# A change to a kernel

A Trainium2 kernel in Tile. Each change is traced through the code before it is run; then its result is given, and at the end why.

## The inputs

From the reference program:

~~~python
D_MODEL = 1024
BATCH = 1
SEQ = 512
DEPTH = 2
GRID_W = 64
CTX_LEN = 256
ALPHA = (2 * DEPTH) ** 0.25
BETA = (8 * DEPTH) ** -0.25
LN_EPS = 1e-6
D_FF = ((math.ceil(8 * D_MODEL / 3) + 255) // 256) * 256
RWKV_HEAD = 64
D_A = 3 * D_MODEL // 4
H_A = D_A // RWKV_HEAD
DECAY_LORA = 64
ICL_LORA = 64
GATE_LORA = 128
GN_EPS = 64e-5
D_B = D_MODEL - D_A
POOL_WINDOWS = (2, 4, 8, 16)
POOL_GROUP = D_B // len(POOL_WINDOWS)
C_RW = 3 * D_A + 2 * DECAY_LORA + 2 * ICL_LORA + GATE_LORA
D_IN_EVEN = C_RW + D_B
NA_HEAD = 64
H_C = D_MODEL // NA_HEAD
NA_KH = 8
NA_KW = 16
N_EVEN = (DEPTH + 1) // 2
N_ODD = DEPTH // 2
kernel_name = 'rwkv7_pool_natten_hybrid_dit'
_drawn_inputs = setup_inputs
def setup_inputs(seed: int = 0) -> dict:
    key = jax.random.key(seed)
    ks = jax.random.split(key, 32)
    D = D_MODEL
    f32 = jnp.float32
    def n(k, shape, s):
        return jax.random.normal(k, shape, f32) * s
    return {
        'x': n(ks[0], (BATCH, SEQ, D), 1.0),
        'c': n(ks[1], (BATCH, D), 1.0),
        'ctx': n(ks[2], (BATCH, CTX_LEN, D), 1.0),
        'c_ctx': n(ks[3], (D,), 1.0),
        'ada_w': n(ks[4], (DEPTH, D, 6 * D), 0.5 * D ** -0.5),
        'ada_b': n(ks[5], (DEPTH, 6 * D), 0.02),
        'ln_g': 1.0 + n(ks[6], (DEPTH, 2, D), 0.05),
        'ln_b': n(ks[7], (DEPTH, 2, D), 0.02),
        'ffn_w1': n(ks[8], (DEPTH, D, D_FF), D ** -0.5),
        'ffn_w3': n(ks[9], (DEPTH, D, D_FF), D ** -0.5),
        'ffn_w2': n(ks[10], (DEPTH, D_FF, D), BETA * D_FF ** -0.5),
        'ev_w_in': n(ks[11], (N_EVEN, D, D_IN_EVEN), D ** -0.5),
        'ev_shift_mu': jax.random.uniform(ks[12], (N_EVEN, 2, C_RW), f32, 0.0, 0.5),
        'ev_w0': jax.random.uniform(ks[13], (N_EVEN, 2, D_A), f32, -6.5, -1.5),
        'ev_w2': n(ks[14], (N_EVEN, 2, DECAY_LORA, D_A), 0.5 * DECAY_LORA ** -0.5),
        'ev_a0': n(ks[15], (N_EVEN, 2, D_A), 0.1),
        'ev_a2': n(ks[16], (N_EVEN, 2, ICL_LORA, D_A), 0.5 * ICL_LORA ** -0.5),
        'ev_g2': n(ks[17], (N_EVEN, GATE_LORA, D_A), GATE_LORA ** -0.5),
        'ev_k_k': 0.85 + n(ks[18], (N_EVEN, D_A), 0.05),
        'ev_k_a': 1.0 + n(ks[19], (N_EVEN, D_A), 0.05),
        'ev_r_k': n(ks[20], (N_EVEN, H_A, RWKV_HEAD), 0.1),
        'ev_lnx_g': 1.0 + n(ks[21], (N_EVEN, D_A), 0.05),
        'ev_lnx_b': n(ks[22], (N_EVEN, D_A), 0.02),
        'ev_pool_w': n(ks[23], (N_EVEN, len(POOL_WINDOWS), POOL_GROUP, POOL_GROUP), POOL_GROUP ** -0.5),
        'ev_pool_scale': 1.0 + n(ks[24], (N_EVEN, D_B), 0.1),
        'ev_w_out': n(ks[25], (N_EVEN, D, D), BETA * D ** -0.5),
        'od_w_in': n(ks[26], (N_ODD, D, 3 * D), D ** -0.5),
        'od_rpb': n(ks[27], (N_ODD, H_C, 2 * NA_KH - 1, 2 * NA_KW - 1), 0.05),
        'od_w_out': n(ks[28], (N_ODD, D, D), BETA * D ** -0.5),
    }
def setup_inputs(seed=0):
    import zlib
    import numpy as np
    out = dict(_drawn_inputs(seed))
    spreads = {}
    factors = {'ctx': 3.487,
     'ada_b': 5.532,
     'ev_w2': 8.0,
     'ev_a0': 8.0,
     'ev_a2': 7.004,
     'ev_k_k': 22.896,
     'ev_k_a': 8.0,
     'ev_r_k': 3.707,
     'ev_lnx_g': 28.449,
     'ev_lnx_b': 64.0,
     'ev_pool_scale': 8.0,
     'od_rpb': 64.0}
    for name, (base, spread) in spreads.items():
        noise = np.random.default_rng([zlib.crc32(name.encode()), seed]).standard_normal(out[name].shape)
        drawn = base * np.exp(spread * noise) if base else spread * noise
        out[name] = __import__('jax').numpy.asarray(drawn.astype(out[name].dtype))
    for name, factor in factors.items():
        out[name] = (out[name] * factor).astype(out[name].dtype)
    return out
~~~

## The kernel

This version passes the check below. Parts that the changes do not touch are left out, as marked.

~~~python
from contextlib import ExitStack, contextmanager, nullcontext
from itertools import islice
from types import SimpleNamespace
import numpy as np
import concourse.bass as bass
import concourse.tile as tile
from concourse import mybir
F32 = mybir.dt.float32
F32R = mybir.dt.float32r
AF = mybir.ActivationFunctionType
ALU = mybir.AluOpType
AX = mybir.AxisListType
PSUM = bass.MemoryType.PSUM
P = 128
NX_, NT_, NS_, NAR_, NA1_, NR_, NY_ = 2, 5, 4, 1, 4, 3, 4
ND_, NK_, NBK_, NGO_, NAW_ = 6, 3, 2, 3, 3
ADA0 = 12
POOL_LO = 1
SETS = 9 * "0123"
STAGES = (
    "cl", "c0", "c1 C0", "c2 C1", "cp", "c3 C2 p9", "c4 C3 p9", "m4", "c5 C4 p9", "free", "m4", "C5 p9 ll", "s14 p18 a20 l0", "s14 p27 a32 l1 L0 l2", "s14 q27 a20 L1 l3 L2", "l4 L3 l5 L4 lp", "gend", "L5", "end",
)
CBG, CAHEAD, CEV, LBG, LAHEAD, LEV_ = 1, 8, 1, 0, 0, 9
CWR_, CWL_ = 3, 3
LATL, KEYL = 9, 0
REST = 1
POOL_S = 0
LEV = dict(c=1, C=2, p=0, s=0, q=1, m=4, a=5, l=5, L=5, X=2)
MIX = (0, 1, 2, 3, 6, 7, 4, 5)
D = 1024
KD = 8
TL, TC = 512, 256
T = TL + TC
NC = T // 64
FF = 22
NP = 6
ALPHA = 4.0 ** 0.25
LN_EPS = 1e-6
GN_EPS = 64e-5
DEC = float(np.exp(-0.5)) * 0.5
V_MU0, V_MU1, V_W0, V_A0, V_KK, V_KA, V_RK, V_LG, V_LB, V_PS, V_AB, V_C = 0, 21, 42, 54, 66, 72, 78, 84, 90, 96, 98, 194
V_NG, V_NB = 210, 242
V_N = 274
C_ID, C_BO, C_BO2, C_SEL, C_KS, C_A12, C_AI, C_MU, C_N = 0, 128, 256, 258, 260, 516, 644, 708, 712
def pieces():
    return ((0, TC, 1), (TC, TL, 0))
def strided(t, dims, offset=0):
    return bass.AP(t.tensor, t.offset + offset, [t.ap[0], *dims])
def chained(*gens):
    for g in gens:
        yield from g
class Kernel:
    def __init__(self, ctx, tc, a, out):
        self.ctx, self.tc, self.nc, self.a, self.out = ctx, tc, tc.nc, a, out
        self.now = 0
        self.ps = {}
        self.const = ctx.enter_context(tc.tile_pool(name="const", bufs=1))
        self.wp = ctx.enter_context(tc.tile_pool(name="wp", bufs=2))
    @contextmanager
    def level(self, level):
        tc, old = self.tc, self.now
        tc.cur_priority += (level - old) * 1000000
        self.now = level
        yield
        tc.cur_priority -= (level - old) * 1000000
        self.now = old
    def bank(self, tag, shape=None):
        t = self.ps[tag].tile([P, 512], F32, name=tag, tag=tag, bufs=self.banks[tag])
        if shape is None:
            return t
        n = int(np.prod(shape))
        names = "abcd"[: len(shape)]
        return t[:, :n].rearrange(
            "p (%s) -> p %s" % (" ".join(names), " ".join(names)), **dict(zip(names, shape))
        )
    def split(self, raw, shape, tag="w", bufs=2, pool=None):
        pool = pool or self.split_pool
        hi = pool.tile(shape, F32R, name=tag + "hi", tag=tag + "hi", bufs=bufs)
        lo = pool.tile(shape, F32R, name=tag + "lo", tag=tag + "lo", bufs=bufs)
        self.nc.scalar.copy(out=hi, in_=raw)
        (self.nc.gpsimd if POOL_LO else self.nc.vector).tensor_tensor(out=lo, in0=raw, in1=hi, op=ALU.subtract)
        return hi, lo
    def weight(self, src, shape):
        raw = self.wp.tile(shape, F32, name="wraw", tag="wraw", bufs=3)
        self.nc.sync.dma_start(out=raw, in_=src)
        return self.split(raw, shape, bufs=2)
    def mm3(self, ps, l, r, first, last, after=None):
        (lh, ll), (rh, rl) = l, r
        mm = self.nc.tensor.matmul
        with self.tc.issue_after(after.ins) if after else nullcontext():
            mm(ps, lhsT=lh, rhs=rh, start=first, stop=False)
        mm(ps, lhsT=lh, rhs=rl, start=False, stop=False)
        self.last = mm(ps, lhsT=ll, rhs=rh, start=False, stop=last)
    def setup(self):
        nc, a = self.nc, self.a
        vec = self.const.tile([P, V_N], F32, name="vec")
        nc.sync.dma_start(out=vec, in_=a.vec)
        cst = self.const.tile([P, C_N], F32, name="cst")
        nc.scalar.dma_start(out=cst, in_=a.cst)
        self.vec, self.cst = vec, cst
        self.ident = cst[:, C_ID:C_ID + 128]
        nh = self.const.tile([P, 16], F32, name="nh")
        nc.vector.memset(nh, -0.5)
        self.nhalf = nh
        self.zero = self.const.tile([P, 256], mybir.dt.bfloat16, name="zero")
        nc.vector.memset(self.zero, 0.0)
        cs = self.const.tile([P, KD, 32], F32, name="cs")
        nc.vector.memset(cs, 0.0)
        cv = vec[:, V_C:V_C + 16].rearrange("p (k i) -> p k i", i=2)
        th = self.const.tile([P, KD, 2], F32, name="th")
# ... lines 111 to 113 left out
        self.cs = cs
        self.modT = self.const.tile([P, 2, 48, 2], F32, name="modT")
# ... lines 116 to 118 left out
        om = self.const.tile([P, 21], F32, name="om")
# ... lines 120 to 122 left out
        hw = self.const.tile([P, 24], F32, name="hw")
        nc.vector.tensor_scalar(out=hw, in0=vec[:, V_W0:V_W0 + 24], scalar1=0.5, scalar2=None, op0=ALU.mult)
        self.hw0, self.ha0 = hw[:, 0:12], hw[:, 12:24]
        hk = self.const.tile([P, 12], F32, name="hk")
# ... lines 127 to 130 left out
    def ada_loads(self, groups, new):
        for layer, g in groups:
            for k in range(KD):
                w = new()
                self.nc.sync.dma_start(out=w, in_=self.a.ada_w[layer, g, :, k, :])
                yield w
# ... lines 137 to 164 left out
    def mod(self, layer, which, k, stream):
        return self.modT[:, layer, which * 8 + k, stream:stream + 1]
    def modulate(self, h, st, pools):
        nc, a = self.nc, self.a
        off, n, _ = pieces()[1 - st]
        nk, parts = KD // len(pools), []
        h[1 - st] = lambda k: tuple(x[:, k % nk, :] for x in parts[k // nk])
        for k in range(KD):
            if k % nk == 0:
                parts.append([pools[k // nk]().tile([P, nk, n], F32R, name=s) for s in ("hhi", "hlo")])
# ... lines 175 to 182 left out
            yield 1
    def project(self, h, src, piece, done):
        off, n, st = piece
        with self.level(self.now - 1):
            w = [self.weight(src[:, 4 * i:4 * i + 4, :], [P, 4, P]) for i in range(2)]
        t = self.bank("g", (n,))
        for k in range(KD):
            wk = tuple(x[:, k % 4, :] for x in w[k // 4])
            self.mm3(t, wk, h[1 - st](k), k == 0, k == KD - 1)
            yield n / T
        with self.level(self.now - 1):
            done(t)
    def shift_mix(self, ft, out):
        nc, v, n = self.nc, self.vec, out.shape[1]
        def done(p):
            nc.scalar.activation(out=out, in_=p, func=AF.Copy, scale=self.om[:, ft:ft + 1])
            for mu, o, i in ((V_MU0, 1, 0), (V_MU1, 0, 1)):
                dst = out[:, o:o + n - 1]
                nc.vector.scalar_tensor_tensor(
                    out=dst, in0=p[:, i:i + n - 1], scalar=v[:, mu + ft:mu + ft + 1], in1=dst, op0=ALU.mult, op1=ALU.add
                )
        return done
    def layer0_mix(self):
# ... lines 206 to 212 left out
        self.pt_d, self.bk_d = groups("pt", [2, P, 4, 65]), groups("bk", [2, P, 2, 4, 64])
# ... lines 214 to 218 left out
        pool = lambda st, name, **kw: st.enter_context(tc.tile_pool(name=name, bufs=1, **kw))
        psum = lambda st, name, tags, side="left": st.enter_context(self.psum(name, tags, side))
        C = [Job(self, p, 0) for p in range(0, NP, 2)]
        L = []
# ... lines 223 to 226 left out
        self.banks = {"g": 2, "k": 1, "w": 2, "c": 1, "S": 1, "y": 1, "s": 1, "v": 2}
        self.right = ExitStack()
        both, first = ExitStack(), ExitStack()
# ... lines 230 to 239 left out
        self.S0 = rp.tile([P, NP, 2, 64], F32, name="S0")
        self.PL = rp.tile([P, NP, NC, 2], F32, name="PL")
        rm = self.rm = fk.tile([P, 4, 65], mybir.dt.bfloat16, name="rm")
        nc.vector.memset(rm, 1.0)
        nc.vector.memset(rm[:, :, 0:1], 0.0)
        with self.level(1):
            z = rp.tile([P, 512], F32, name="z", tag="x", bufs=NX_)
# ... lines 247 to 251 left out
        wslot = lambda: self.wp.tile([P, 512], F32, name="wraw", tag="wraw", bufs=3)
        def new(sets):
            slots = iter(99 * [(n, t) for t in ("lh", "lh", "tok") for n in sets])
            def tile():
                n, t = next(slots)
                return self.sets[n].tile([P, 512], F32, name="aw", tag=t, bufs=4 if t == "lh" else 2)
            return tile
        for _ in self.adas([(0, g) for g in range(4)], lambda: self.bank("g"), new("0123"), 16, wslot):
# ... lines 260 to 263 left out
        for _ in self.modulate(h, 1, [lambda: self.lp[1]]):
# ... lines 265 to 267 left out
        later = chained(*(j.prep() for j in L[:1]))
# ... lines 269 to 317 left out
        for _ in L[NP - 1].readouts():
            pass
        both.close()
    def loras(self, h, piece):
        nc, a = self.nc, self.a
        for i in range(3):
            t = self.lora[piece[2]][i] = self.lp[piece[2]].tile([P, piece[1]], F32, name="lora", tag="lora", bufs=3)
            yield from self.project(h, a.w_in[18 + i], piece, self.shift_mix(18 + i, t))
            if i == 0:
                nc.scalar.activation(out=t, in_=t, func=AF.Tanh)
            if i == 2:
                nc.scalar.activation(out=t, in_=t, func=AF.Tanh, scale=0.5)
                nc.vector.tensor_scalar(out=t, in0=t, scalar1=0.5, scalar2=0.5, op0=ALU.mult, op1=ALU.add)
    def keys(self, p, groups):
        nc, a, V, fp = self.nc, self.a, self.nc.vector, self.fk
        tile = lambda nm, l=64: fp.tile([P, 4, l], F32, name=nm, tag="de", bufs=ND_)
        flat = lambda t: t.rearrange("p c l -> p (c l)")
        tt = lambda o, x, y, op=ALU.mult: V.tensor_tensor(out=o, in0=x, in1=y, op=op)
        lw = fp.tile([P, 3, 128], F32, name="lw", tag="lw", bufs=1)
        nc.sync.dma_start(out=lw, in_=a.lora[p])
        for g in groups:
            low = [by_group(l, g) for l in zip(*self.lora)]
            k, kk, r = (fp.tile([P, 4, 64], F32, name=n, tag="kr", bufs=NK_) for n in ("k", "kk", "r"))
# ... lines 341 to 343 left out
            for d in range(2):
# ... lines 345 to 350 left out
                q, bk = tile("q", 65), fp.tile([P, 2, 4, 64], F32, name="bk", tag="bkd", bufs=NBK_)
# ... lines 352 to 385 left out
    def go(self, name, n=T):
        return self.fp.tile([P, n], F32, name=name, tag="go", bufs=NGO_)
    def gemm(self, h, p, piece):
        nc, a, cst, V = self.nc, self.a, self.cst, self.nc.vector
# ... lines 390 to 392 left out
        def project(ft, name):
            t = self.go(name, n)
            yield from self.project(h, a.w_in[ft], piece, self.shift_mix(ft, t))
            nc.sync.dma_start(out=self.rkv_d[ft][st], in_=t)
            return t
# ... lines 398 to 402 left out
        with self.level(self.now - 1):
# ... lines 404 to 406 left out
            nr = self.rp.tile([P, 2 * nt], F32, name="nr", tag="nr", bufs=2)
# ... lines 408 to 420 left out
    def pools(self, h, piece):
        for g in range(2):
            yield from self.project(h, self.a.w_in[21 + g], piece, self.pool_tile(g, piece))
    def at(self, level, gen):
        while True:
            with self.level(level):
                c = next(gen, None)
            if c is None:
                return
            yield c
    def emit(self, *parts):
        live = [[level, iter(g), n, 0.0] for level, g, n in parts if n]
        while live:
            e = min(live, key=lambda e: e[3] / e[2])
            with self.level(e[0]):
                c = next(e[1], None)
            if c is None:
                live.remove(e)
            else:
                e[3] += c
    @contextmanager
    def psum(self, name, tags, side="left"):
        with self.tc.tile_pool(name=name, bufs=1, space=PSUM, side=side) as ps:
            for t in tags:
                self.ps[t] = ps
            yield
    def pool_tile(self, g, piece):
        nc, a, vec = self.nc, self.a, self.vec
        V = nc.vector
        off, n, _ = piece
        pooled = self.go("pooled", n)
        nc.sync.dma_start(out=pooled, in_=a.inv_count[g][:, off:off + n])
        pw = self.rp.tile([P, 64], F32, name="pw", tag="pw", bufs=1)
        nc.sync.dma_start(out=pw, in_=a.pool_w[g])
        def done(ps):
            W = n + 16
# ... lines 457 to 475 left out
            for h in range(2):
                rows = slice(64 * h, 64 * h + 64)
                nc.tensor.matmul(pp[rows, :], lhsT=pw[rows, :], rhs=pooled[rows, :], start=True, stop=True)
            nc.scalar.activation(out=b[0][:, 0:n], in_=pp, func=AF.Copy, scale=vec[:, V_PS + g:V_PS + g + 1])
            for i in range(n // 256):
                nc.gpsimd.dma_start(out=self.mix_d[6 + g][off // 256 + i], in_=b[0][:, 256 * i:256 * i + 256])
        return done
    def norm_constants(self):
        nc, cp = self.nc, self.const
        self.ones = cp.tile([P, P], F32, name="ones")
        nc.vector.memset(self.ones, 1.0 / D)
        lng, lnb = (self.vec[:, v:v + 32].rearrange("p (w k) -> p w k", k=KD) for v in (V_NG, V_NB))
        self.ab = cp.tile([P, 4, 2, KD], F32, name="ab")
        for i, v in enumerate((lng, lnb)):
            nc.vector.tensor_scalar(out=self.ab[:, :, i], in0=v, scalar1=ALPHA, scalar2=None, op0=ALU.mult)
        self.lng, self.lnb = lng, lnb
        self.AB = cp.tile([P, 3, 2, KD, 2], F32, name="AB")
    def join_norm(self, i):
        V = self.nc.vector
        layer, sh = ((0, 3), (1, 0), (1, 3))[i]
        m = lambda w: self.modT[:, layer, 8 * w:8 * w + 8, :]
        wide = lambda t: t.unsqueeze(2).broadcast_to([P, KD, 2])
        A, B = self.AB[:, i, 0], self.AB[:, i, 1]
        V.tensor_tensor(out=A, in0=m(sh + 1), in1=wide(self.lng[:, i]), op=ALU.mult)
        V.tensor_tensor(out=B, in0=m(sh + 1), in1=wide(self.lnb[:, i]), op=ALU.mult)
        V.tensor_tensor(out=B, in0=B, in1=m(sh), op=ALU.add)
    def context(self, wide, pool):
        f = self.cx = Flow(self, pool, "c", 0, TC, 1, "s", CBG, wide=wide, slots=dict(t=3, ln=4, f=2, wraw=CWR_, whi=3, wlo=CWL_))
        f.load()
        f.mix()
        self.join_norm(0)
        for part in (f.mixer_out(0, self.a.w_out, MIX), f.ffn(0, pool, 5, 6)):
            for _ in part:
                pass
    def context_keys(self, pool, after):
        nc, a, f = self.nc, self.a, self.cx
        self.kc = []
        f.lo = nc.vector
        yield from f.normed(1)
        for m in range(KD):
            kc = tuple(pool.tile([P, TC], F32R, name="kc%s%d" % (s, m)) for s in ("hi", "lo"))
            ps = f.bank()
            yield from f.column(ps, a.wk[m], KD, f.act, after=after)
            nc.scalar.copy(out=kc[0], in_=ps)
            nc.vector.tensor_tensor(out=kc[1], in0=ps, in1=kc[0], op=ALU.subtract)
            self.kc.append(kc)
        self.vc = pool.tile([P, 2, D], F32, name="vc")
        yield from self.value_tiles(f, lambda t, cs: self.vc[:, t, cs], lambda: self.bank("v"))
    def value_tiles(self, f, dst, bank):
        nc, a = self.nc, self.a
        for half in range(2):
            cs = slice(512 * half, 512 * half + 512)
            banks = [bank() for _ in range(f.n // P)]
            for k in range(KD):
                w = f.weight(a.wv[k, :, cs], [P, 512])
                for t, b in enumerate(banks):
                    self.mm3(b, tuple(x[:, k, P * t:P * t + P] for x in f.h), w, k == 0, k == KD - 1)
                    yield 1
            for t, b in enumerate(banks):
                (nc.vector.tensor_copy if t % 2 else nc.scalar.copy)(out=dst(t, cs), in_=b)
    def values(self, ap, f):
        nc = self.nc
        v = ap.tile([P, 4, D], F32, name="v")
        vs = ap.tile([P, 3, D], F32, name="vs")
        yield from self.value_tiles(f, lambda t, cs: v[:, t, cs], lambda: self.next_bank())
        for t in range(3):
            nc.sync.dma_start(out=vs[0:64, t, :], in_=v[64:128, t, :])
            nc.sync.dma_start(out=vs[64:128, t, :], in_=v[0:64, t + 1, :])
        self.v = v, vs
    def next_bank(self):
        self.turn += 1
        return self.bank("yw"[self.turn % 2])
    def queries(self, ap, f, m):
        nc, a = self.nc, self.a
        V = nc.vector
        new = lambda nm, n: [ap.tile([P, n], F32R, name=nm + s, tag=nm + s, bufs=2) for s in ("hi", "lo")]
        q, k = self.qk[m] = new("q", TL), new("k", TL)
        for j, src in enumerate((a.wq, a.wk)):
            ps = self.bank("w", (TL,))
            yield from f.column(ps, src[m], KD, f.act)
            if j:
                nc.scalar.copy(out=k[0], in_=ps)
                V.tensor_tensor(out=k[1], in0=ps, in1=k[0], op=ALU.subtract)
            else:
                nc.scalar.mul(out=q[0], in_=ps, mul=0.125)
                V.scalar_tensor_tensor(out=q[1], in0=ps, scalar=0.125, in1=q[0], op0=ALU.mult, op1=ALU.subtract)
    def attention(self, ap, f, m, o):
        nc, a = self.nc, self.a
        V, mm = nc.vector, nc.tensor.matmul
        v, vs = self.v
        (q, k), kc, vc = self.qk[m], self.kc[m], self.vc
        bm = []
        for j in range(2):
            run = ap.tile([P, 272], F32, name="run", tag="run", bufs=2)
            for hf in range(2):
                off = 16 + (2 * m + j) * 480 + 8 * hf
                src = bass.AP(a.rpb.tensor, a.rpb.offset + off, [[32, 8], [1, 8], [1, 272]])
                nc.sync.dma_start(out=run[64 * hf:64 * hf + 64, :], in_=src)
            b = ap.tile([P, 3, 256], F32, name="bm", tag="bm", bufs=3)
            for ty in range(3):
                nc.gpsimd.tensor_tensor(out=b[:, ty], in0=run[:, 8 * ty:8 * ty + 256], in1=self.mask[:, ty], op=ALU.add)
            bm.append(b)
        po = self.bank("s", (4, P))
        for cb in range(4):
            ty = (0, 1, 1, 2)[cb]
            gs = (0, 1, 3, 4)[cb]
            sT = [None] * 2
            for j in range(2):
                hd = slice(64 * j, 64 * j + 64)
                ps = self.bank("y")
                lq = tuple(x[hd, cb * P:cb * P + P] for x in q)
                self.mm3(ps[:, 0:256], lq, tuple(x[hd, 64 * gs:64 * gs + 256] for x in k), True, True)
                self.mm3(ps[:, 256:512], lq, tuple(x[hd, :] for x in kc), True, True)
                loc = ps[:, 0:256].rearrange("p (g r c) -> p g r c", g=4, r=8)
                V.tensor_tensor(
                    out=loc, in0=loc, in1=bm[j][:, ty, ::-1].rearrange("p (r g c) -> p g r c", g=4, r=8), op=ALU.add
                )
                mx = ap.tile([P, 2], F32, name="mx", tag="mx", bufs=4)
                V.tensor_reduce(out=mx[:, 0:1], in_=ps, axis=AX.X, op=ALU.max, negate=True)
                s = f.tmp("s")
                nc.scalar.activation(out=s, in_=ps, func=AF.Exp, bias=mx[:, 0:1], accum_out=mx[:, 1:2])
                V.reciprocal(out=mx[:, 1:2], in_=mx[:, 1:2])
                nc.gpsimd.tensor_scalar(out=s, in0=s, scalar1=mx[:, 1:2], scalar2=0.0, op0=ALU.mult, op1=ALU.add)
                pt = self.bank("v", (4, P))
                for i in range(4):
                    nc.tensor.transpose(out=pt[:, i, :], in_=s[:, i * P:i * P + P], identity=self.ident)
                sT[j] = f.tmp("sT", "ln").rearrange("p (i t) -> p i t", i=4)
                nc.scalar.copy(out=sT[j], in_=pt)
                yield 1
            for i in range(4):
                for j in range(2):
                    if i < 2:
                        src = v[:, gs // 2 + i] if gs % 2 == 0 else vs[:, gs // 2 + i]
                    else:
                        src = vc[:, i - 2]
                    hc = slice((2 * m + j) * 64, (2 * m + j) * 64 + 64)
                    mm(po[64 * j:64 * j + 64, cb, :], lhsT=src[:, hc], rhs=sT[j][:, i, :], start=i == 0, stop=i == 3)
            if cb % 2:
                cs = slice(P * cb - P, P * cb + P)
                done = po[:, cb - 1:cb + 1].rearrange("p c t -> p (c t)")
                if m < KD - 1:
                    nc.scalar.copy(out=o[:, m, cs], in_=done)
                else:
                    hi, lo = f.act(m)
                    nc.scalar.copy(out=hi[:, cs], in_=done)
                    V.tensor_tensor(out=lo[:, cs], in0=done, in1=hi[:, cs], op=ALU.subtract)
    def mixed(self, f, o):
        for k in range(KD - 1):
            hi, lo = f.act(k)
            self.nc.scalar.copy(out=hi, in_=o[:, k, :])
            self.nc.vector.tensor_tensor(out=lo, in0=o[:, k, :], in1=hi, op=ALU.subtract)
            yield 1
    def latents(self, right):
        nc, a, tc, ctx = self.nc, self.a, self.tc, self.ctx
        self.turn = 0
        pool = lambda st, name, side="left": st.enter_context(tc.tile_pool(name=name, bufs=1, side=side))
        kv = pool(ctx, "kv")
        psl = self.psum("psl", "y")
        self.banks["y"] = 3
        ctx.enter_context(psl)
        f = Flow(self, pool(ctx, "lp"), "l", TC, TL, 0, "ywywy", LBG, dict(t=3, ln=4, f=2, whi=3, wlo=3))
        f.load()
        f.mix()
        run = lambda g: [None for _ in g]
        with self.level(LATL):
            run(f.mixer_out(0, a.w_out, MIX))
        with ExitStack() as st:
            gp = pool(st, "gp")
            new = lambda: gp.tile([P, 512], F32, name="aw", tag="aw", bufs=NAW_)
            md = lambda: gp.tile([P, 512], F32, name="md", tag="aw", bufs=NAW_)
            self.emit((LATL, f.ffn(0, gp, 4, 5), 528), (LATL, self.adas([(1, g) for g in range(12)], lambda: self.bank("v"), new, NAW_ - 1, md), 150))
            last = self.last
            self.join_norm(1)
            self.join_norm(2)
            with self.level(KEYL):
                run(self.context_keys(kv, last))
            run(f.normed(1))
        right.close()
        with ExitStack() as st:
            ap = pool(st, "ap")
            self.mask = ap.tile([P, 3, 256], F32, name="mask")
            nc.scalar.dma_start(out=self.mask, in_=a.mask)
            self.qk = [None] * KD
            o = ap.tile([P, KD, TL], F32, name="o")
            run(self.values(ap, f))
            run(self.queries(ap, f, 0))
            for m in range(KD):
                parts = [(0, self.attention(ap, f, m, o), 8)]
                if m + 1 < KD:
                    parts.append((0, self.queries(ap, f, m + 1), 16))
                else:
                    parts.append((0, self.mixed(f, o), 7))
                self.emit(*parts)
        run(f.mixer_out(2, a.w_out1))
        run(f.ffn(1, pool(ctx, "gp1"), 11, 16))
        run(f.normed(3, True))
    def run(self):
        self.setup()
        self.layer0_mix()
        self.latents(self.right)
class Flow:
    def __init__(self, kern, pool, prefix, off, n, stream, banks, bg, slots, wide=None):
        self.K, self.nc, self.pool, self.prefix = kern, kern.nc, pool, prefix
        self.ahead, self.ev = (CAHEAD, CEV) if stream else (LAHEAD, LEV_)
        self.off, self.n, self.stream, self.banks, self.bg = off, n, stream, banks, bg
        self.slots, self.turn, self.halves = slots, 0, []
        self.lo = kern.nc.gpsimd if stream else kern.nc.vector
        wide = self.wide = wide or pool
        self.xz = wide.tile([P, KD, n], F32, name=prefix + "xz")
        self.h = tuple(wide.tile([P, KD, n], F32R, name=prefix + s) for s in ("hhi", "hlo"))
    def tmp(self, name, tag="t"):
        return self.pool.tile([P, self.n], F32, name=name, tag=self.prefix + tag, bufs=self.slots[tag])
    def bank(self, n=None):
        self.turn += 1
        n = n or self.n
        if len(self.banks) > 1:
            return self.K.bank(self.banks[self.turn % len(self.banks)], (n,))
        if not self.halves:
            self.halves.append(self.K.bank(self.banks, (2, 256)))
        return self.halves[0][:, self.turn % 2, 0:n]
    def load(self):
        nc = self.nc
        for k in range(KD):
            nc.sync.dma_start(out=self.xz[:, k, :], in_=self.K.a.xp[:, k, self.off:self.off + self.n])
            nc.gpsimd.tensor_scalar(
                out=self.xz[:, k, :], in0=self.xz[:, k, :], scalar1=ALPHA, scalar2=0.0, op0=ALU.mult, op1=ALU.add
            )
    def act(self, k):
        return tuple(x[:, k, :] for x in self.h)
    def weight(self, src, shape):
        tile = lambda s, t: self.wide.tile(shape, t, name="w" + s, tag=self.prefix + "w" + s, bufs=self.slots["w" + s])
        with self.K.level(self.ahead):
            return self.fetch(tile, src, shape)
    def fetch(self, tile, src, shape):
        raw = tile("raw", F32) if self.stream else self.K.wp.tile(shape, F32, name="wraw", tag="wraw", bufs=3)
        hi, lo = tile("hi", F32R), tile("lo", F32R)
        self.nc.sync.dma_start(out=raw, in_=src)
        self.nc.scalar.copy(out=hi, in_=raw)
        self.lo.tensor_tensor(out=lo, in0=raw, in1=hi, op=ALU.subtract)
        return hi, lo
    def column(self, ps, src, nk, act, order=None, after=None):
        w, order = {}, order or range(nk)
        for k in order:
            i = k // 4
            if i not in w:
                w[i] = self.weight(src[:, 4 * i:min(4 * i + 4, nk), :], [P, min(4, nk - 4 * i), P])
            self.K.mm3(ps, tuple(x[:, k % 4, :] for x in w[i]), act(k), k == order[0], k == order[-1], after)
            yield 1
    def gated(self, layer, which, m, ps):
        z = self.xz[:, m, :]
        self.nc.vector.scalar_tensor_tensor(
            out=z, in0=ps, scalar=self.K.mod(layer, which, m, self.stream), in1=z, op0=ALU.mult, op1=ALU.add
        )
    def sums(self, m):
        K, nc = self.K, self.nc
        V, G = nc.vector, nc.gpsimd
        tt = lambda o, x, y, op, e=V: e.tensor_tensor(out=o, in0=x, in1=y, op=op)
        z = [self.xz[:, k, :] for k in range(KD)]
        if m == 0:
            pm = self.bank()
            nc.tensor.matmul(pm, lhsT=K.ones, rhs=z[0], start=True, stop=True)
            s = self.tmp("s", "ln")
            nc.scalar.mul(out=s, in_=pm, mul=float(KD))
            for k in range(KD):
                tt(z[k], z[k], s, ALU.subtract, G if k else V)
        sq = self.tmp("sq") if m else self.tmp("s2", "ln")
        nc.scalar.activation(out=sq, in_=z[m], func=AF.Square)
        if m == 0:
            self.s1, self.s2 = self.tmp("s1", "ln"), sq
        elif m == 1:
            tt(self.s1, z[0], z[1], ALU.add)
# ... lines 747 to 750 left out
    def normed(self, i, last=False):
        K, nc, n = self.K, self.nc, self.n
        V, G = nc.vector, nc.gpsimd
        tt = lambda o, x, y, op, e=V: e.tensor_tensor(out=o, in0=x, in1=y, op=op)
        z = [self.xz[:, k, :] for k in range(KD)]
        nt = n // P
        p2 = self.bank(2 * nt)
        mu, sv = self.tmp("mu", "ln"), self.pool.tile([P, 2, nt], F32, name="sv", tag=self.prefix + "sv", bufs=1)
        for t in range(nt):
            for j, x in enumerate((self.s1, self.s2)):
                nc.tensor.matmul(
                    p2[:, 2 * t + j:2 * t + j + 1], lhsT=x[:, t * P:t * P + P], rhs=K.ones[:, 0:1], start=True, stop=True
                )
        V.tensor_copy(sv.rearrange("p j t -> p t j"), p2.rearrange("p (t j) -> p t j", j=2))
        p1 = self.bank()
        nc.tensor.matmul(p1, lhsT=K.ones, rhs=self.s1, start=True, stop=True)
        mean, rs = sv[:, 0], sv[:, 1]
        tt(mean, mean, mean, ALU.mult)
        V.scalar_tensor_tensor(out=rs, in0=rs, scalar=LN_EPS, in1=mean, op0=ALU.add, op1=ALU.subtract)
        tt(rs, rs, K.nhalf[:, 0:nt], ALU.pow, G)
        nc.scalar.copy(out=mu, in_=p1)
        pr = self.bank()
        for t in range(nt):
            nc.tensor.matmul(
                pr[:, t * P:t * P + P], lhsT=rs[:, t:t + 1].broadcast_to([P, P]), rhs=K.ident, start=True, stop=True
            )
        rs = self.tmp("rs", "ln")
        nc.scalar.copy(out=rs, in_=pr)
        yield 1
        for k in range(KD):
            nk = self.tmp("n")
            tt(nk, z[k], mu, ALU.subtract, G if k % 2 else V)
            tt(nk, nk, rs, ALU.mult)
            raw = self.tmp("raw")
            if last:
                nc.scalar.activation(
                    out=raw, in_=nk, func=AF.Identity, scale=K.lng[:, i, k:k + 1], bias=K.lnb[:, i, k:k + 1]
                )
                nc.sync.dma_start(out=K.out[:, k, :], in_=raw)
                continue
            st = self.stream
            nc.scalar.activation(
                out=raw, in_=nk, func=AF.Identity, scale=K.AB[:, i, 0, k, st:st + 1], bias=K.AB[:, i, 1, k, st:st + 1]
            )
            if not (st and i):
                G.tensor_scalar(
                    out=z[k], in0=nk, scalar1=K.ab[:, i, 0, k:k + 1], scalar2=K.ab[:, i, 1, k:k + 1], op0=ALU.mult, op1=ALU.add
                )
            hi, lo = self.act(k)
            nc.scalar.copy(out=hi, in_=raw)
            tt(lo, raw, hi, ALU.subtract)
            yield 1
    def mixer_out(self, i, src, order=None):
        layer = i // 2
        for m in range(KD):
            ps = self.bank()
            yield from self.column(ps, src[m], KD, self.act, order)
            with self.K.level(self.ev):
                self.gated(layer, 2, m, ps)
            with self.K.level(self.bg):
                self.sums(m)
        with self.K.level(self.bg):
            yield from self.normed(i)
# ... lines 814 to 826 left out
    def ffn(self, layer, gp, per, bufs):
        K, nc, n, a = self.K, self.nc, self.n, self.K.a
        for f0 in range(0, FF, per):
            fs = range(f0, min(f0 + per, FF))
            g = {}
            for f in fs:
                pl = [self.bank() for _ in range(2)]
                for ps, src in zip(pl, (a.w1, a.w3)):
                    yield from self.column(ps, src[layer, f], KD, self.act)
                g[f] = gp.tile([P, 2, n], F32R, name="g", tag=self.prefix + "g", bufs=bufs)
                with K.level(self.ev):
                    sl = self.tmp("sl", "f")
                    nc.scalar.activation(out=sl, in_=pl[0], func=AF.Silu)
                    nc.vector.tensor_tensor(out=sl, in0=sl, in1=pl[1], op=ALU.mult)
                    nc.scalar.copy(out=g[f][:, 0], in_=sl)
                    nc.vector.tensor_tensor(out=g[f][:, 1], in0=sl, in1=g[f][:, 0], op=ALU.subtract)
            for m in range(KD):
                ps = self.bank()
                yield from self.column(ps, a.w2[layer, m][:, fs[0]:fs[-1] + 1, :], len(fs), lambda k: (g[f0 + k][:, 0], g[f0 + k][:, 1]))
                with K.level(self.ev):
                    self.gated(layer, 5, m, ps)
                if fs[-1] == FF - 1:
                    with K.level(self.bg):
                        self.sums(m)
class Job:
    def __init__(self, kern, pair, sg, after=None):
        self.K, self.nc, self.pair, self.sg, self.after = kern, kern.nc, pair, sg, after
        self.hd = [slice(0, 64), slice(64, 128)]
        self.v = "v" if sg else "w"
    def m(self, l, nm, shape, n=1):
        return self.sets[l].tile([P, *shape], F32, name=nm, tag=nm, bufs=n)
    def x(self, nm, shape):
        return self.K.rp.tile([P, *shape], F32, name=nm, tag="x", bufs=NX_)
    def t(self, nm, shape):
        return self.K.rp.tile([P, *shape], F32, name=nm, tag="t", bufs=NT_)
    def s(self, nm, shape=(4, 64)):
        return self.K.rp.tile([P, *shape], F32, name=nm, tag="s", bufs=NS_)
    def prep(self):
        self.sets = []
        yield from self.head()
        yield from self.inverse()
    def head(self):
        K, nc, hd = self.K, self.nc, self.hd
        V = nc.vector
        self.turn = K.jobs % 2
        K.jobs += 1
        self.AR = K.rp.tile([P, 16, 64], F32, name="AR", tag="AR", bufs=NAR_)
# ... lines 874 to 877 left out
        ST = self.ST = [K.rp.tile([P, 2, 4, 2, 64], F32, name="ST", tag="ST", bufs=4) for h in range(2)]
# ... lines 879 to 907 left out
    def value_group(self, l, p):
        K, nc, hd, sg = self.K, self.nc, self.hd, self.sg
        v, vr = self.s("v", (256,)), self.s("vr", (256,))
        nc.sync.dma_start(out=v, in_=by_group(K.rkv_d[12 + p], sg))
        vs = v
# ... lines 913 to 916 left out
        pt = K.bank("w", (2, 2, 2, 64))
# ... lines 918 to 922 left out
        for q in range(2):
            for h in range(2):
                self.evac(self.ST[h][hd[1 - h], l, q::2], pt[hd[q], :, :, h, :], q == h)
    def evac(self, out, in_, act):
        if act:
            self.nc.scalar.copy(out=out, in_=in_)
        else:
            self.nc.vector.tensor_copy(out, in_)
    def scores(self, l, d, bk):
        K, nc, hd, cst = self.K, self.nc, self.hd, self.K.cst
        V, LH = nc.vector, self.LH[l][d]
        tt = lambda o, x, y, op=ALU.mult: V.tensor_tensor(out=o, in0=x, in1=y, op=op)
        m_ks = cst[:, C_KS + 128 * d:C_KS + 128 * d + 128].unsqueeze(1)
        if d == 0:
            self.RB[l], self.A1[l] = self.m(l, "RB", (8, 64)), K.rp.tile([P, 8, 64], F32, name="A1", tag="A1", bufs=NA1_)
        us, du = slice(8 * l + 4 * d, 8 * l + 4 * d + 4), slice(4 * d, 4 * d + 4)
        ps = [K.bank("w", (4, 128)) for _ in range(2)]
# ... lines 940 to 948 left out
        nc.scalar.copy(out=self.AR[:, us], in_=pb[:, :, 0:64])
# ... lines 950 to 954 left out
        K, nc, hd = self.K, self.nc, self.hd
        pt = K.bank("w", (2, 4, 64))
# ... lines 957 to 968 left out
    def inverse(self):
        K, nc, hd, cst = self.K, self.nc, self.hd, self.K.cst
        V = nc.vector
        tt = lambda o, x, y: V.tensor_tensor(out=o, in0=x, in1=y, op=ALU.mult)
        red = lambda o, x, neg=True: V.tensor_reduce(out=o, in_=x, axis=AX.X, op=ALU.add, negate=neg)
        L, X, XT, pr = (self.t(n, (256,)) for n in ("L", "X", "XT", "pr"))
# ... lines 975 to 987 left out
        Z = K.rp.tile([P, 8, 8], F32, name="Z", tag="Z", bufs=1)
# ... lines 989 to 997 left out
        nc.scalar.copy(out=XT.rearrange("p (j t) -> p j t", t=16), in_=X.rearrange("p (t j) -> p j t", t=16))
        Tm = [self.t("T", (8, 64)) for _ in range(2)]
        TT = self.TT = [self.m(l, "TT", (8, 64)) for l in range(2)]
        for src, t, dst in ((X, td[0], Tm), (XT, td[1], TT)):
# ... lines 1002 to 1007 left out
        mm = nc.tensor.matmul
        lo = [slice(64 * h, 64 * h + 32) for h in range(2)]
# ... lines 1010 to 1012 left out
        def s1(g):
            px = K.bank(self.v, (8, 64))
            for u, h in uh:
                mm(px[hd[h], u, :], lhsT=A1[g][hd[h], u, :], rhs=Tm[g][hd[h], u, :], start=True, stop=True)
            X1[g] = self.t("X1", (8, 64))
            nc.scalar.copy(out=X1[g], in_=px)
        def s2(g):
            p1 = K.bank(self.v, (8, 32))
            for u, h in uh:
                mm(p1[lo[h], u, :], lhsT=TT[g][lo[h], u, 0:32], rhs=X1[g][lo[h], u, 0:32], start=True, stop=True,
                   tile_position=(64 * h, 64 * h))
            for h in range(2):
                V.tensor_tensor(out=Tm[g][lo[h], :, 0:32], in0=Tm[g][lo[h], :, 0:32], in1=p1[lo[h]], op=ALU.subtract)
        def s3(g):
            p2 = K.bank(self.v, (8, 64))
            for u, h in uh:
                mm(p2[hd[h], u, :], lhsT=X1[g][hd[h], u, :], rhs=TT[g][hd[h], u, :], start=True, stop=True)
            V.tensor_tensor(out=TT[g], in0=TT[g], in1=p2, op=ALU.subtract)
        def s4(g):
            p3 = K.bank(self.v, (8, 32))
            for u, h in uh:
                mm(p3[up[h], u, :], lhsT=A1[g][lo[h], u, 32:64], rhs=Tm[g][lo[h], u, 0:32], start=True, stop=True,
                   tile_position=(64 * h, 64 * h + 32))
            for h in range(2):
                nc.scalar.copy(out=Tm[g][up[h], :, 0:32], in_=p3[up[h]])
        def s5(g):
            p4 = K.bank(self.v, (8, 32))
            for u, h in uh:
                mm(p4[lo[h], u, :], lhsT=Tm[g][up[h], u, 0:32], rhs=TT[g][up[h], u, 32:64], start=True, stop=True,
                   tile_position=(64 * h + 32, 64 * h))
            for h in range(2):
                nc.scalar.mul(out=TT[g][lo[h], :, 32:64], in_=p4[lo[h]], mul=-1.0)
# ... lines 1045 to 1048 left out
    def chain(self):
        K, nc, hd, p, sg = self.K, self.nc, self.hd, self.pair, self.sg
        V = nc.vector
        LH, TOK, RB, TT, ST = self.LH, self.TOK, self.RB, self.TT, self.ST
        mm = nc.tensor.matmul
# ... lines 1054 to 1056 left out
        for si in range(4):
# ... lines 1058 to 1061 left out
            g = K.rp.tile([P, 2, 2, 64], F32, name="g", tag="g", bufs=2)
# ... lines 1063 to 1102 left out
            for d in range(2):
                key = p, grp(d, sg)
                if key not in K.Y:
                    own = sg and p == 2
                    K.Y[key] = (K.yp if own else K.rp).tile([P, 2, 4, 64], F32, name="Y", tag="Y", bufs=2)
# ... lines 1108 to 1113 left out
    def readouts(self):
        K, nc, hd, rp = self.K, self.nc, self.hd, self.K.rp
        V = nc.vector
        tt = lambda o, x, y, op=ALU.mult: V.tensor_tensor(out=o, in0=x, in1=y, op=op)
        tile = lambda nm: rp.tile([P, 4, 64], F32, name=nm, tag="ro", bufs=NR_)
        for l, g in [(l, g) for g in ((1, 2) if self.sg else (0,)) for l in range(2)]:
# ... lines 1120 to 1126 left out
            st = rp.tile([P, 4, 6], F32, name="st", tag="st", bufs=2)
            mv = rp.tile([P, 4, 2], F32, name="mv", tag="mv", bufs=2)
# ... lines 1129 to 1156 left out
def grp(d, q):
    return (q, (0, 2, 1)[q])[d]
def rev(s):
    return 3 - s if s < 4 else 15 - s
def by_group(streams, g):
    return streams[0][:, 256 * g - 256:256 * g] if g else streams[1]
# ... lines 1163 to 1180 left out
def _inv_count():
    out = np.zeros((2, P, T), np.float32)
    for i, w in enumerate((2, 4, 8, 16)):
        for off, n, _ in pieces():
            t = np.arange(n)
            cnt = np.clip(t + w // 2, 0, n) - np.clip(t - w // 2, 0, n)
            out[i // 2, 64 * (i % 2):64 * (i % 2) + 64, off:off + n] = (1.0 / cnt).astype(np.float32)
    return out
def _mask():
    out = np.zeros((P, 3, 8, 32), np.float32)
    for ty, (c0, k0) in enumerate(((0, 0), (16, 8), (48, 32))):
        for h in range(2):
            for c in range(8):
                col = c0 + 8 * h + c
                s = min(max(col - 8, 0), 48)
                kc = k0 + np.arange(32)
                out[64 * h + c:64 * h + 64:8, ty] = np.where((kc >= s) & (kc < s + 16), 0.0, -1e30)
    return out.reshape(P, 3, 256)[:, :, ::-1]
def layout(x, c, ctx, c_ctx, ada_w, ada_b, ln_g, ln_b, ffn_w1, ffn_w3, ffn_w2, ev_w_in, ev_shift_mu, ev_w0, ev_w2,
           ev_a0, ev_a2, ev_g2, ev_k_k, ev_k_a, ev_r_k, ev_lnx_g, ev_lnx_b, ev_pool_w, ev_pool_scale, ev_w_out,
           od_w_in, od_rpb, od_w_out):
    A = np.asarray
# ... lines 1203 to 1230 left out
def kernel(**inputs):
# ... lines 1232 to 1235 left out
    args = {
        n: nc.dram_tensor(n, v.shape, mybir.dt.from_np(v.dtype), kind="ExternalInput").ap() for n, v in arrays.items()
    }
    out = nc.dram_tensor("out", (P, KD, TL), F32, kind="ExternalOutput").ap()
# ... lines 1240 to 1246 left out
~~~

## The check

Each version is built for the chip and then run in the instruction-level simulator with its race detector on. The run must end, and the outputs must be finite and agree with the reference within bounds. A version can fail by a data race, a semaphore race, a deadlock, NaN or inf, wrong values, a read of memory that it has not written, or a refusal by the build. The simulator fills memory that was never written with NaN and refuses most reads of bytes that still belong to an earlier tile. Tile gives a tile its slot at its first write; tiles of one tag take their slots in the order in which the code first writes them, while other ready work may be reordered; a deadlock over slots is found when the kernel is built. The race detector takes semaphore waits and drains, with what follows from them, as order. Queue order serves between TensorE's matmuls and transposes, except in the row-tile case below; on another engine it does not order a compute instruction's write after an earlier compute instruction's read, whatever the distance. It also counts as data races, when nothing orders them, two engines on one PSUM bank and 32-partition quadrant, reads included; two matmuls from different row tiles of one tiling mode into one bank and quadrant; and two Pool instructions in which different Q7 cores both read or both write the same 16 partitions, the cores being counted from each operand's start partition. A wait on an engine's compute instruction covers its earlier compute instructions. Most reads of SBUF or PSUM bytes last written under another tensor's name are refused, padding included.

## Change 1, to the kernel above

~~~diff
--- before.py
+++ after.py
@@ -24,6 +24,7 @@
 CWR_, CWL_ = 3, 3
 LATL, KEYL = 9, 0
 REST = 1
+ALEAD = 6
 POOL_S = 0
 LEV = dict(c=1, C=2, p=0, s=0, q=1, m=4, a=5, l=5, L=5, X=2)
 MIX = (0, 1, 2, 3, 6, 7, 4, 5)
@@ -559,66 +560,107 @@
             else:
                 nc.scalar.mul(out=q[0], in_=ps, mul=0.125)
                 V.scalar_tensor_tensor(out=q[1], in0=ps, scalar=0.125, in1=q[0], op0=ALU.mult, op1=ALU.subtract)
-    def attention(self, ap, f, m, o):
+    def biases(self, ap, m):
         nc, a = self.nc, self.a
-        V, mm = nc.vector, nc.tensor.matmul
-        v, vs = self.v
-        (q, k), kc, vc = self.qk[m], self.kc[m], self.vc
-        bm = []
+        bm = self.bm[m] = []
         for j in range(2):
             run = ap.tile([P, 272], F32, name="run", tag="run", bufs=2)
             for hf in range(2):
                 off = 16 + (2 * m + j) * 480 + 8 * hf
                 src = bass.AP(a.rpb.tensor, a.rpb.offset + off, [[32, 8], [1, 8], [1, 272]])
                 nc.sync.dma_start(out=run[64 * hf:64 * hf + 64, :], in_=src)
-            b = ap.tile([P, 3, 256], F32, name="bm", tag="bm", bufs=3)
+            b = ap.tile([P, 3, 256], F32, name="bm", tag="bm", bufs=4)
             for ty in range(3):
                 nc.gpsimd.tensor_tensor(out=b[:, ty], in0=run[:, 8 * ty:8 * ty + 256], in1=self.mask[:, ty], op=ALU.add)
             bm.append(b)
-        po = self.bank("s", (4, P))
-        for cb in range(4):
-            ty = (0, 1, 1, 2)[cb]
-            gs = (0, 1, 3, 4)[cb]
-            sT = [None] * 2
-            for j in range(2):
-                hd = slice(64 * j, 64 * j + 64)
-                ps = self.bank("y")
-                lq = tuple(x[hd, cb * P:cb * P + P] for x in q)
-                self.mm3(ps[:, 0:256], lq, tuple(x[hd, 64 * gs:64 * gs + 256] for x in k), True, True)
-                self.mm3(ps[:, 256:512], lq, tuple(x[hd, :] for x in kc), True, True)
-                loc = ps[:, 0:256].rearrange("p (g r c) -> p g r c", g=4, r=8)
-                V.tensor_tensor(
-                    out=loc, in0=loc, in1=bm[j][:, ty, ::-1].rearrange("p (r g c) -> p g r c", g=4, r=8), op=ALU.add
-                )
-                mx = ap.tile([P, 2], F32, name="mx", tag="mx", bufs=4)
-                V.tensor_reduce(out=mx[:, 0:1], in_=ps, axis=AX.X, op=ALU.max, negate=True)
-                s = f.tmp("s")
-                nc.scalar.activation(out=s, in_=ps, func=AF.Exp, bias=mx[:, 0:1], accum_out=mx[:, 1:2])
-                V.reciprocal(out=mx[:, 1:2], in_=mx[:, 1:2])
-                nc.gpsimd.tensor_scalar(out=s, in0=s, scalar1=mx[:, 1:2], scalar2=0.0, op0=ALU.mult, op1=ALU.add)
-                pt = self.bank("v", (4, P))
-                for i in range(4):
-                    nc.tensor.transpose(out=pt[:, i, :], in_=s[:, i * P:i * P + P], identity=self.ident)
-                sT[j] = f.tmp("sT", "ln").rearrange("p (i t) -> p i t", i=4)
-                nc.scalar.copy(out=sT[j], in_=pt)
-                yield 1
-            for i in range(4):
-                for j in range(2):
-                    if i < 2:
-                        src = v[:, gs // 2 + i] if gs % 2 == 0 else vs[:, gs // 2 + i]
-                    else:
-                        src = vc[:, i - 2]
-                    hc = slice((2 * m + j) * 64, (2 * m + j) * 64 + 64)
-                    mm(po[64 * j:64 * j + 64, cb, :], lhsT=src[:, hc], rhs=sT[j][:, i, :], start=i == 0, stop=i == 3)
-            if cb % 2:
-                cs = slice(P * cb - P, P * cb + P)
-                done = po[:, cb - 1:cb + 1].rearrange("p c t -> p (c t)")
-                if m < KD - 1:
-                    nc.scalar.copy(out=o[:, m, cs], in_=done)
-                else:
-                    hi, lo = f.act(m)
-                    nc.scalar.copy(out=hi[:, cs], in_=done)
-                    V.tensor_tensor(out=lo[:, cs], in0=done, in1=hi[:, cs], op=ALU.subtract)
+    def block(self, calls):
+        first = None
+        for c in calls:
+            with self.tc.issue_after(first.ins) if first else nullcontext():
+                i = c()
+            first = first or i
+    def probabilities(self, ap, m, cb):
+        nc = self.nc
+        V, mm = nc.vector, nc.tensor.matmul
+        (q, k), kc, bm = self.qk[m], self.kc[m], self.bm[m]
+        ty, gs = (0, 1, 1, 2)[cb], (0, 1, 3, 4)[cb]
+        banks = [self.bank("y") for _ in range(2)]
+        def score(j, c, i):
+            hd = slice(64 * j, 64 * j + 64)
+            r, cs = (kc, slice(0, TC)) if c else (k, slice(64 * gs, 64 * gs + 256))
+            return lambda: mm(
+                banks[j][:, 256 * c:256 * c + 256], lhsT=q[i == 2][hd, cb * P:cb * P + P], rhs=r[i == 1][hd, cs], start=i == 0, stop=i == 2
+            )
+        self.block([score(j, c, i) for c in range(2) for i in range(3) for j in (1, 0)])
+        out = []
+        for j in range(2):
+            ps = banks[j]
+            loc = ps[:, 0:256].rearrange("p (g r c) -> p g r c", g=4, r=8)
+            V.tensor_tensor(
+                out=loc, in0=loc, in1=bm[j][:, ty, ::-1].rearrange("p (r g c) -> p g r c", g=4, r=8), op=ALU.add
+            )
+            mx = ap.tile([P, 2], F32, name="mx", tag="mx", bufs=6)
+            V.tensor_reduce(out=mx[:, 0:1], in_=ps, axis=AX.X, op=ALU.max, negate=True)
+            s = ap.tile([P, 512], F32, name="s", tag="s", bufs=6)
+            nc.scalar.activation(out=s, in_=ps, func=AF.Exp, bias=mx[:, 0:1], accum_out=mx[:, 1:2])
+            V.reciprocal(out=mx[:, 1:2], in_=mx[:, 1:2])
+            nc.gpsimd.tensor_scalar(out=s, in0=s, scalar1=mx[:, 1:2], scalar2=0.0, op0=ALU.mult, op1=ALU.add)
+            out.append(s)
+        self.probs[m, cb] = out
+    def turned(self, f, m, cb):
+        nc = self.nc
+        s = self.probs.pop((m, cb))
+        pt = [self.bank("v", (4, P)) for _ in range(2)]
+        turn = lambda j, i: lambda: nc.tensor.transpose(out=pt[j][:, i, :], in_=s[j][:, i * P:i * P + P], identity=self.ident)
+        self.block([turn(j, i) for j in (1, 0) for i in range(4)])
+        out = self.sT[m, cb] = []
+        for j in (1, 0):
+            out.insert(0, f.tmp("sT", "ln").rearrange("p (i t) -> p i t", i=4))
+            nc.scalar.copy(out=out[0], in_=pt[j])
+    def weighted(self, f, m, cb, o):
+        nc = self.nc
+        V, mm = nc.vector, nc.tensor.matmul
+        v, vs = self.v
+        sT, gs = self.sT.pop((m, cb)), (0, 1, 3, 4)[cb]
+        po = self.po[:, cb // 2, cb % 2]
+        def part(i, j):
+            src = self.vc[:, i - 2] if i > 1 else (vs if gs % 2 else v)[:, gs // 2 + i]
+            hc = slice((2 * m + j) * 64, (2 * m + j) * 64 + 64)
+            return lambda: mm(po[64 * j:64 * j + 64, :], lhsT=src[:, hc], rhs=sT[j][:, i, :], start=i == 0, stop=i == 3)
+        self.block([part(i, j) for i in range(4) for j in range(2)])
+        if cb % 2:
+            cs = slice(P * cb - P, P * cb + P)
+            done = self.po[:, cb // 2].rearrange("p c t -> p (c t)")
+            if m < KD - 1:
+                nc.scalar.copy(out=o[:, m, cs], in_=done)
+            else:
+                hi, lo = f.act(m)
+                nc.scalar.copy(out=hi[:, cs], in_=done)
+                V.tensor_tensor(out=lo[:, cs], in0=done, in1=hi[:, cs], op=ALU.subtract)
+    def attention(self, ap, f, o):
+        self.bm, self.probs, self.sT = {}, {}, {}
+        self.po = self.bank("s", (2, 2, P))
+        steps = [(m, cb) for m in range(KD) for cb in range(4)]
+        later, mixed = chained(*(self.queries(ap, f, m) for m in range(1, KD))), self.mixed(f, o)
+        more = lambda n: [None for _ in islice(later, n)]
+        self.biases(ap, 0)
+        self.probabilities(ap, *steps[0])
+        more(ALEAD)
+        for i in range(len(steps) + 1):
+            if i < len(steps) and steps[i][1] == 0 and steps[i][0] < KD - 1:
+                self.biases(ap, steps[i][0] + 1)
+            if i + 1 < len(steps):
+                self.probabilities(ap, *steps[i + 1])
+            more(2)
+            if i < len(steps):
+                self.turned(f, *steps[i])
+            if i:
+                self.weighted(f, *steps[i - 1], o)
+            more(2)
+            if i > 4 * KD - 4:
+                list(islice(mixed, 2))
+        more(99)
+        list(mixed)
     def mixed(self, f, o):
         for k in range(KD - 1):
             hi, lo = f.act(k)
@@ -659,13 +701,7 @@
             o = ap.tile([P, KD, TL], F32, name="o")
             run(self.values(ap, f))
             run(self.queries(ap, f, 0))
-            for m in range(KD):
-                parts = [(0, self.attention(ap, f, m, o), 8)]
-                if m + 1 < KD:
-                    parts.append((0, self.queries(ap, f, m + 1), 16))
-                else:
-                    parts.append((0, self.mixed(f, o), 7))
-                self.emit(*parts)
+            self.attention(ap, f, o)
         run(f.mixer_out(2, a.w_out1))
         run(f.ffn(1, pool(ctx, "gp1"), 11, 16))
         run(f.normed(3, True))
~~~

### Trace

1. The diff in order:
- `ALEAD = 6` is a new constant.
- `biases` is split out of `attention`. Tag "bm" goes from 3 to 4 bufs, and the lists are kept in `self.bm[m]`.
- `block` runs matmul closures with `issue_after` on the first one.
- `probabilities` writes two "y" banks, "mx" (6 bufs) and a new tag "s" in `ap` (6 bufs of 2 KiB). The old `s` was in Flow's "t".
- `turned` writes two "v" banks and two "ln" tiles.
- `weighted` writes `self.po`, one "s" bank for the whole attention.
- `attention` becomes a software pipeline over 32 steps, replacing the `emit` loop in `latents`.

2. Space. `ap` holds:
- mask 3072, o 16384, v 16384, vs 12288
- q and k: four tags × 2 × 2048 = 16384
- run 2 × 1088 = 2176, bm 4 × 3072 = 12288
- mx 6 × 32 = 192, s 6 × 2048 = 12288

That totals 91456. Flow "l" has xz and two h tiles, 49152, plus 15 × 2048 = 30720 for t, ln, f, whi and wlo, plus sv 32: 79904. `kv` has 16 × 1024 + 8192 = 24576. `wraw` has 3 × 2048 = 6144. The printed `const` tiles, padded to 32 bytes, sum to 7808. The total is 209888. The Trainium skill's SBUF page gives about 208 KiB usable, so about 2,900 bytes are left. The pool behind `split_pool` and some `const` lines are left out, so a small uncertainty stays. The printed tiles fit.

3. Is every q and k emitted before its scores? `queries` yields 16 times, and k's copies follow the 16th yield, so query m is complete at pull 16m + 1. `probabilities` for step 4m is emitted at i = 4m − 1, after 6 + 4(4m − 1) = 16m + 2 pulls. For m = 1 that is 18 against 17. For m = 4 it is 66 against 65. For m = 7 it is 114 against 113, and the generator's end runs the tail. One pull to spare each time; closed by the count.

4. Can q's 2 slots block? The q of m + 2 is written at pull 16(m + 1) + 9 = 16m + 25, which falls in i = 4m + 4. The last score of m, step 4m + 3, is emitted at i = 4m + 2. The old reader precedes the new writer in code, and k comes later still. No cycle.

5. Score operands. `mm3` gives (lh, rh), (lh, rl), (ll, rh). The closure gives i=0 `q[0], r[0]`; i=1 `q[0], r[1]`; i=2 `q[1], r[0]`. These are the same, with start at i=0 and stop at i=2. `j` and `c` are arguments of `score`, so there is no late binding. The key slice is 64·gs to 64·gs + 256, and gs = 4 ends at 512. Context uses 0:256.

6. Row tiles. j = 0 and j = 1 contract over partitions 0–63 and 64–127, so they are different row tiles and now alternate. Do they share a bank? `banks[j]` gives each its own "y" tile. On reuse of a slot, the new tile follows the old tile's Exp read, which waited for the old matmuls. c = 0 and c = 1 of one j share a row tile. The c = 1 start clears bits only after c = 0 has accumulated its three products, as queue order on TensorE places them. Closed.

7. Slot order for "y". `banks[1]` is written first and takes the earlier slot; `banks[0]` takes the next. Three slots serve two live tiles, and the older pair is freed by ACT without needing the newer pair. `issue_after` only points back to the first matmul, so it adds no cycle.

8. "bm", "s", "mx", "ln".
- biases(m + 1) is emitted at i = 4m. Then m and m + 1 hold four tiles; the last reader of m − 1, step 4m − 1, was emitted at i = 4m − 2. Four are enough.
- At iteration i, "s" holds steps i and i + 1, four of six; mx has the same count or less.
- "ln" holds `sT` of i − 1 and i, four of four. The tiles of i − 2 were read by `weighted` one iteration earlier. mu, rs, s1 and s2 had their last readers in `normed(1)`. No deadlock.

9. `turned`. Both "v" banks are filled, j = 1 first, and each is copied by ACT into `out[0]` right after its insertion. The second insertion, for j = 0, leaves `out[0]` as j = 0 and `out[1]` as j = 1. The `weighted` index `sT[j]` agrees. The transposes contract over 128 partitions, so there is one row tile. The fp32 input `s` was written by Exp over 512 columns and scaled in place by Pool from partition 0; its mx column is written by `accum_out` and then the reciprocal. All bytes are written first.

10. `self.po` as one tile for eight head pairs. The view (2, 2, 128) fills exactly one bank. Does a start of cb + 1 clear an open group? Per quadrant pair only one group is open: the four i of one j finish before the next block's start, in TensorE issue order. j = 0 and j = 1 lie in different quadrants. Does the copy of cb 0–1 collide with the matmuls of cb 2, or cb 3's copy with the next m? Tile serializes two engines on one bank within a tensor, and both accesses name the same tile; closed. No other printed code uses bank "s" here: Flow's banks are "ywywy" and `queries` uses "w".

11. Value operands. For gs 1 and 3, `vs` indexes 0–2, within 3. For gs 0 and 4, `v` indexes 0, 1 and 2, 3. i = 2, 3 read `vc[:, 0]` and `vc[:, 1]`. This equals the old choice.

12. The last head pair writes `f.act(7)`, and `mixed` writes act 0–6, while the queries read all of `f.h`. The final query tail is emitted by i = 27. `mixed` starts at i = 29 and `weighted(7, 1)` is at i = 30, so the reads come first in the trace and Tile adds the waits. `o[:, 6]` gets its second half at i = 28, before `mixed` reads it. Pulls at i = 29 to 32 total eight for seven items, and `list(mixed)` finishes. `weighted` for step 31 runs at i = 32, so the last columns of act(7) are written before `mixer_out(2)`.

13. Builder details. `first.ins` needs matmul and transpose to return instruction handles. `self.last` already does so for matmul; for transpose, a TensorE matmul variant, the printed code has no other use of the return. Nothing printed contradicts it. New engine operands are legal: Pool touches only SBUF, and VectorE reads one PSUM input with one SBUF input.

14. Weighing. No ordering, slot, index or value fault was found. The riskiest new access is the score read of q and k one pull after their emission, closed by 16m + 2 ≥ 16m + 1. Space is the residual doubt, with about 2,900 bytes left on the printed sum. The forecast is a pass.

Verdict before the run: it passes the check (chance of passing: 83 in 100).

### Result

The version passed the check.

## Why change 1 passed

A near version read memory that it had not written, or went out of bounds:

~~~text
RuntimeError: Attempt to read data for sbuf tensor o_18442 (id: 2804) accessed memory that's potentially conflicting with
  - g_17185 (line 869, 
~~~

From that version to this one:

~~~diff
--- before.py
+++ after.py
@@ -642,5 +642,5 @@
         self.po = self.bank("s", (2, 2, P))
         steps = [(m, cb) for m in range(KD) for cb in range(4)]
-        later = chained(*(self.queries(ap, f, m) for m in range(1, KD)), self.mixed(f, o))
+        later, mixed = chained(*(self.queries(ap, f, m) for m in range(1, KD))), self.mixed(f, o)
         more = lambda n: [None for _ in islice(later, n)]
         self.biases(ap, 0)
@@ -658,5 +658,8 @@
                 self.weighted(f, *steps[i - 1], o)
             more(2)
+            if i > 4 * KD - 4:
+                list(islice(mixed, 2))
         more(99)
+        list(mixed)
     def mixed(self, f, o):
         for k in range(KD - 1):
~~~

The place most easily broken is the read of `o` in `mixed`. It copies all of `o[:, k, :]`, while `weighted` fills each head pair in two halves, the second at `cb` 3.

For head pair 6 the second half belongs to step 27 and is written by `weighted` in iteration 28. The guard `if i > 4 * KD - 4` lets `mixed` start only at i = 29, after that call. Iterations 29 to 32 cover k = 0 to 6.

The near version put `mixed` at the end of `later`. The seven query generators yield 112 times, and 6 + 4·27 = 114 pulls are made by the end of i = 26. So k = 0 and 1 were issued there, k = 2 to 5 in i = 27, and k = 6 on pull 119. That pull is in the first `more(2)` of i = 28, before `weighted` of step 27.

`o[:, 6, 256:512]` was then read unwritten. The message names an `o` tensor and an older `g`, likely the `ffn` tile whose bytes `o` reuses; it does not print the column or the reading instruction, so k = 6 follows from the count.

The deciding rule is the message's: most reads of bytes still held under another tile's name are refused, this one included. The pull order comes from the code.

On a chip. No chip run of this version is shown, and a pass in the simulator leaves that open.

The trace in hindsight. The forecast was right. Step 12 decided it: `o[:, 6]` completes at i = 28 and `mixed` starts at i = 29, eight pulls for seven items, all confirmed on recount. Step 14 ranked the score read of q and k as riskiest; its count, 16m + 2 against 16m + 1, also holds, but the near version broke at the place of step 12.

The space sum recounts to 209888, leaving about 2,900 bytes. Step 2 rested partly on left-out lines; the pass settles that doubt. Step 13 overstates its condition: `block` guards with `if first` and `first = first or i`, so a transpose that returned None would only have dropped the `issue_after` edge, and the pass does not show whether it returns a handle. Step 12's order was followed from the code, not guessed.

To carry over. When a consumer generator is moved into a software pipeline, count the pulls against the iteration that emits the producer's last partial write, here the second half of each head of `o`, and check that the first full read of that head is emitted after it.
